# A change to a kernel

A Trainium2 kernel in Tile. Each change is traced through the code before it is run; then its result is given, and at the end why.

## The inputs

From the reference program:

~~~python
D_MODEL = 1024
BATCH = 1
SEQ = 128
DEPTH = 1
DEC_BATCH = 1
DEC_SEQ = 512
PAST_LEN = 128
GRID_W = 64
N_HEADS = 8
HEAD_DIM = 64
V_DIM = 2 * HEAD_DIM
D_ATTN = N_HEADS * 2 * HEAD_DIM
N_POOL_GROUPS = 4
POOL_WINDOWS = (2, 4, 8, 16)
D_POOL = D_MODEL // 2
POOL_GROUP_DIM = D_POOL // N_POOL_GROUPS
D_FF = 2816
CONV_W = 3
ROPE_BASE = 10000.0
Q_BLOCK = 128
EPS = 1e-6
D_IN = D_POOL + 3 * D_ATTN + 2 * D_MODEL
kernel_name = "hybrid_pool_diffattn_prefix_dit_step"
_drawn_inputs = setup_inputs
def setup_inputs(seed: int = 0) -> dict:
    key = jax.random.key(seed)
    ks = jax.random.split(key, 26)
    nrm = jax.random.normal
    f32 = jnp.float32
    return {
        "x_prompt": nrm(ks[0], (BATCH, SEQ, D_MODEL), f32),
        "x_sample": nrm(ks[1], (DEC_BATCH, DEC_SEQ, D_MODEL), f32),
        "cache_k": nrm(ks[2], (DEC_BATCH, DEPTH, PAST_LEN, N_HEADS, 2, HEAD_DIM), f32),
        "cache_v": nrm(ks[3], (DEC_BATCH, DEPTH, PAST_LEN, N_HEADS, V_DIM), f32),
        "c": nrm(ks[4], (DEC_BATCH, D_MODEL), f32),
        "c_ctx": nrm(ks[5], (D_MODEL,), f32),
        "w_ada": nrm(ks[6], (DEPTH, D_MODEL, 6 * D_MODEL), f32) * D_MODEL ** -0.5,
        "b_ada": nrm(ks[7], (DEPTH, 6 * D_MODEL), f32) * 0.01,
        "w_in": nrm(ks[8], (DEPTH, D_MODEL, D_IN), f32) * D_MODEL ** -0.5,
        "w_pool": nrm(ks[9], (DEPTH, N_POOL_GROUPS, POOL_GROUP_DIM, POOL_GROUP_DIM), f32) * POOL_GROUP_DIM ** -0.5,
        "pool_scale": 1.0 + 0.1 * nrm(ks[10], (DEPTH, D_POOL), f32),
        "w_proj_a": nrm(ks[11], (DEPTH, D_POOL, D_MODEL), f32) * D_POOL ** -0.5,
        "w_proj_b": nrm(ks[12], (DEPTH, D_ATTN, D_MODEL), f32) * D_ATTN ** -0.5,
        "w_out": nrm(ks[13], (DEPTH, D_MODEL, D_MODEL), f32) * D_MODEL ** -0.5,
        "lam_q1": nrm(ks[14], (DEPTH, HEAD_DIM), f32) * 0.1,
        "lam_k1": nrm(ks[15], (DEPTH, HEAD_DIM), f32) * 0.1,
        "lam_q2": nrm(ks[16], (DEPTH, HEAD_DIM), f32) * 0.1,
        "lam_k2": nrm(ks[17], (DEPTH, HEAD_DIM), f32) * 0.1,
        "subln_w": 1.0 + 0.1 * nrm(ks[18], (DEPTH, V_DIM), f32),
        "norm1_w": 1.0 + 0.1 * nrm(ks[19], (DEPTH, D_MODEL), f32),
        "norm2_w": 1.0 + 0.1 * nrm(ks[20], (DEPTH, D_MODEL), f32),
        "w_ffn_in": nrm(ks[21], (DEPTH, D_MODEL, 2 * D_FF), f32) * D_MODEL ** -0.5,
        "ffn_conv_w": nrm(ks[22], (DEPTH, CONV_W, D_FF), f32) * CONV_W ** -0.5,
        "ffn_conv_b": nrm(ks[23], (DEPTH, D_FF), f32) * 0.01,
        "w_ffn_out": nrm(ks[24], (DEPTH, D_FF, D_MODEL), f32) * D_FF ** -0.5,
        "final_norm_w": 1.0 + 0.1 * nrm(ks[25], (D_MODEL,), f32),
    }
def setup_inputs(seed=0):
    import zlib
    import numpy as np
    out = dict(_drawn_inputs(seed))
    spreads = {}
    factors = {'b_ada': 3.771,
     'lam_q1': 200.0,
     'ffn_conv_b': 8.0,
     'cache_k': 3.519,
     'cache_v': 3.011,
     'lam_q2': 5.131}
    for name, (base, spread) in spreads.items():
        noise = np.random.default_rng([zlib.crc32(name.encode()), seed]).standard_normal(out[name].shape)
        drawn = base * np.exp(spread * noise) if base else spread * noise
        out[name] = __import__('jax').numpy.asarray(drawn.astype(out[name].dtype))
    for name, factor in factors.items():
        out[name] = (out[name] * factor).astype(out[name].dtype)
    return out
~~~

## The kernel

This version passes the check below. Parts that the changes do not touch are left out, as marked.

~~~python
import math
from contextlib import ExitStack
import numpy as np
import concourse.bass as bass
import concourse.tile as tile
from concourse import mybir
from concourse._compat import with_exitstack
from concourse.masks import make_identity
F32 = mybir.dt.float32
F32R = mybir.dt.float32r
AF = mybir.ActivationFunctionType
ALU = mybir.AluOpType
AX = mybir.AxisListType
PSUM = bass.MemoryType.PSUM
P = 128
D = 1024
KD = D // P
LAT = 512
PRO = 128
TOK = LAT + PRO
HALF = TOK // 2
NT = TOK // P
NH = 8
HD = 64
NG = 4
FF = 2816
# ... lines 27 to 58 left out
def trunk_kernel(ctx: ExitStack, tc: tile.TileContext, a: dict, o: list):
# ... lines 60 to 77 left out
    wpool = ctx.enter_context(tc.tile_pool(name="wpool", bufs=4))
    res = ctx.enter_context(tc.tile_pool(name="res", bufs=1))
# ... lines 80 to 85 left out
        return psS.tile([P, 2, 512], F32, tag="S", name=name)
    def bankP(name):
        return psP.tile([P, 2, 512], F32, tag="P", name=name)
# ... lines 89 to 97 left out
    def wload(src, shape, name, eng=nc.vector):
        n = shape[0] * shape[1]
        raw = wpool.tile([P, 1024], F32, tag="raw", name=f"raw_{name}", bufs=3)
        rv = raw[:, :n]
        nc.sync.dma_start(rv.rearrange("p (a b) -> p a b", a=shape[0]), src)
        hi = wpool.tile([P, 1024], F32R, tag="whi", name=f"whi_{name}")
        lo = wpool.tile([P, 1024], F32R, tag="wlo", name=f"wlo_{name}")
# ... lines 105 to 108 left out
    def wcols(w, c0, ncol, k0, nk, name, eng=nc.vector):
        src = w[k0 * P:(k0 + nk) * P, c0:c0 + ncol].rearrange("(k p) n -> p k n", p=P)
# ... lines 111 to 123 left out
    def mm(out, s, m, start, stop, more=False):
        pin(nc.tensor.matmul(out, s, m, start=start, stop=stop, skip_group_check=more))
# ... lines 126 to 131 left out
    def proj(ps, w, act, nk, c0=0, halves=(0, 1)):
# ... lines 133 to 160 left out
    sc = const.tile([P, 2, KD], F32, tag="silu", name="silu")
# ... lines 162 to 177 left out
    def ada_acc(pool, col, hf, name, tag="acc", part=None):
        c0 = col + hf * 512
# ... lines 180 to 184 left out
            raw = wpool.tile([P, 2, 512], F32, tag="raw", name=f"raw_{name}{hf}{u}", bufs=3)
# ... lines 186 to 196 left out
    def acc_split(acc, name):
        hi = wpool.tile([P, 2, 512], F32R, tag="whi", name=f"bh_{name}")
        lo = wpool.tile([P, 2, 512], F32R, tag="wlo", name=f"bl_{name}")
# ... lines 200 to 207 left out
    def rows_cols(pool, ps):
# ... lines 209 to 212 left out
        pc = bank1("pc_n2")
# ... lines 214 to 219 left out
    def acc_bcast(acc, dst, cols, name):
        hi, lo = acc_split(acc, name)
# ... lines 222 to 230 left out
        nc.scalar.activation(r, ss, AF.Sqrt, bias=eps, scale=1.0 / D)
        nc.vector.reciprocal(r, r)
        return r
    with tc.tile_pool(name="boot", bufs=1, reuse_waits="tile") as boot:
# ... lines 235 to 251 left out
        for ap, r0 in ((a["norm1_w"], V_N1), (a["norm2_w"], V_N2), (a["pool_scale"], V_PS),
                       (a["ffn_conv_b"], V_CB), (a["subln_w"], V_SUB)):
# ... lines 254 to 259 left out
        def ada_load(which, col, q):
            c0 = col + q * 256
# ... lines 262 to 266 left out
            raw = wraw[i] = wpool.tile([P, 1024], F32, tag="raw", name=f"raw_first{i}", bufs=3)
# ... lines 268 to 297 left out
        SS, TURN, SPLIT, SUM, STEP, FIRST = {}, {}, {}, {}, {}, {}
# ... lines 299 to 310 left out
        def x_out(t):
            dst, src = xT[:, :, t * P:(t + 1) * P], TURN[t].rearrange("p b (j n) -> p (b j) n", j=4)
# ... lines 313 to 351 left out
        def h_hi(k):
            for c, sl in SEG:
                pin(nc.scalar.activation(hT[0][:, k, sl], xT[:, k, sl], AF.Identity,
                                         bias=modc["sh1"][:, k, c:c + 1], scale=modc["sc1"][:, k, c:c + 1]))
# ... lines 356 to 365 left out
        def w_lo(i):
            hi, lo = (x.rearrange("p k n -> p (k n)") for x in FIRST[i])
# ... lines 368 to 407 left out
    G, sig = {}, {}
# ... lines 409 to 411 left out
        ps = bank2(f"ps_g{i}{j}")
        proj(ps, gate_load(j, i), hT, KD)
        G[j, i] = ps
# ... lines 415 to 430 left out
    with tc.tile_pool(name="att", bufs=2, reuse_waits="tile") as att:
        cos = hp_.tile([P, LAT], F32, tag="u2", name="cos")
        sin = hp_.tile([P, LAT], F32, tag="u3", name="sin")
        CK, CV = {}, {}
        def cache_load(kind, i):
            src, dst, n = {"ck": (cache_k, CK, 2), "cv": (cache_v, CV, 1)}[kind]
# ... lines 437 to 469 left out
        def q_part(h, ps=None, bank=bankP):
# ... lines 471 to 482 left out
        def MAPS(pair):
            lo, hi = slice(0, HD), slice(HD, P)
# ... lines 485 to 491 left out
        def between(h, bank=bankS):
            ps = bank(f"mx{h}")
            if 0 <= h < NH:
                tr(ps[:, 0, :P], Y[h][:, LAT:TOK])
            if h + 1 < NH:
                tr(ps[:, 0, P:2 * P], CK[(h + 1) // 2][:, (h + 1) % 2 * P:((h + 1) % 2 + 1) * P])
            for b in range(2):
                for i, x in enumerate(SQ.get(h - 2, ())):
                    c = 32 * b + h - 2
                    mm(ps[:40, 1, :HALF], onecol[:, 39 - c:79 - c], x[:, b * HALF:(b + 1) * HALF],
                       b + i == 0, b + i == 2)
            if 0 <= h < NH:
                nk = att.tile([P, P], F32, tag="nk", name=f"nk{h}", bufs=1)
                nc.scalar.copy(nk, ps[:, 0, :P])
                nc.gpsimd.dma_start(nck[:, h * P:(h + 1) * P], nk)
            if h + 1 < NH:
                k_split(h + 1, ps[:, 0, P:2 * P], slice(0, P))
            if h == 2:
                nc.vector.tensor_copy(ssq, ps[:40, 1, :HALF])
            elif h > 2:
                nc.vector.tensor_tensor(ssq, ssq, ps[:40, 1, :HALF], ALU.add)
        def k_part(h, ps=None):
            if ps is None:
                w = weights("k", h)
                ps = bankP(f"psk{h}")
                yield from proj_steps(ps, w, hT)
            y = rope(ps, f"k{h}", 1.0)
            k_split(h, y, slice(P, KEYS))
# ... lines 520 to 522 left out
        def v_part(hp):
            w = weights("v", hp)
            c0 = hp * 256
# ... lines 526 to 530 left out
            nc.vector.tensor_tensor(vp[1][0][:, 0, :], CV[hp], f(vp[0][0][:, 0, :]), ALU.subtract)
            for j, ts in enumerate(((0, 1), (2, 3), (4,))):
                pair = bank1(f"psv{hp}{j}").rearrange("p (t n) -> p t n", t=2)
                for t in ts:
                    for k in range(KD):
# ... lines 536 to 538 left out
                        mm3(pair[:, t % 2, :], hh, hl, wh[:, k % 4, :], wl[:, k % 4, :], k == 0, k == KD - 1)
                        if k % 2 and (t, k) != (ts[-1], KD - 1):
                            yield
                ps, vh, vl = pair[:, :len(ts), :], vp[0][j + 1], vp[1][j + 1]
                if j == 2:
                    nv = att.tile([P, 256], F32, tag="nk", name=f"nv{hp}", bufs=1)
                    nc.scalar.copy(nv, ps[:, 0, :])
                    nc.gpsimd.dma_start(ncv[:, c0:c0 + 256], nv)
                nc.scalar.copy(vh, ps)
                nc.vector.tensor_tensor(vl, ps, f(vh), ALU.subtract)
                if j < 2:
                    yield True
        def scores(out, h, m, q0, k0, n):
            qd, ql = Q[h]
            k = K[h][m]
            mm(out, qd[m][:, q0:q0 + P], k[:, k0:k0 + n], True, False)
            mm(out, ql[m][:, q0:q0 + P], k[:, k0:k0 + n], False, True)
        def attend(h, t, m):
# ... lines 557 to 569 left out
            for i, s, n, bufs in maps:
                nc.vector.tensor_reduce(nm[:, i:i + 1], s, AX.XY, ALU.max, negate=True)
                p = att.tile([P, n], F32, tag=f"p{i}{n}", name=f"p{i}_{name}", bufs=bufs)
                nc.scalar.activation(p.rearrange("p (b n) -> p b n", b=s.shape[1]), s, AF.Exp,
                                     bias=nm[:, i:i + 1], accum_out=z[:, i:i + 1])
# ... lines 575 to 578 left out
                nc.vector.tensor_tensor(z[:, 1:2], z[:, 1:2], neglam, ALU.mult)
                nc.scalar.activation(p, p, AF.Copy, scale=z[:, 1:2])
                nc.vector.scalar_tensor_tensor(A[h, t], A[h, t], z[:, 0:1], p, ALU.mult, ALU.add)
        def turned(h, i):
            k0 = 2 * i
            pt = bankS(f"pat{h}{k0}")
            for i in range(2):
                if k0 + i < 5:
                    for t in range(4):
                        tr(pt[:, i, t * P:(t + 1) * P], A[h, t][:, (k0 + i) * P:(k0 + i + 1) * P])
            if k0 == 4:
                tr(pt[:, 1, :P], A[h, 4])
            th = att.tile([P, 2, 512], F32R, tag="th", name=f"th{h}{k0}")
            tl = att.tile([P, 2, 512], F32R, tag="tl", name=f"tl{h}{k0}")
            if k0 < 4:
                nc.scalar.copy(th, pt)
                nc.vector.tensor_tensor(tl, pt, f(th), ALU.subtract)
            else:
                fl = "p b n -> p (b n)"
                nc.scalar.copy(th.rearrange(fl)[:, :TOK], pt.rearrange(fl)[:, :TOK])
                nc.vector.tensor_tensor(tl.rearrange(fl)[:, :TOK], pt.rearrange(fl)[:, :TOK],
                                        f(th.rearrange(fl)[:, :TOK]), ALU.subtract)
            TT[h, k0] = pt, th, tl
        def values(h, i):
            vh, vl = V[h // 2]
            vc = slice((h % 2) * P, (h % 2 + 1) * P)
            if i == 0:
                PO[h] = bank1(f"po{h}")
            po, k0 = PO[h], 2 * i
            pt, th, tl = TT[h, k0]
            for i in range(2):
                kt = k0 + i
                if kt < 5:
                    mm3(po, vh[kt][:, vc], vl[kt][:, vc], th[:, i, :], tl[:, i, :], kt == 0, kt == 4)
            if k0 < 4:
# ... lines 614 to 618 left out
            sq = att.tile([P, TOK], F32, tag="rsh", name=f"sq{h}")
            nc.gpsimd.tensor_tensor(sq, oraw[:, h, :], oraw[:, h, :], ALU.mult)
            sh = att.tile([P, TOK], F32R, tag="th", name=f"sqh{h}")
            sl = att.tile([P, TOK], F32R, tag="tl", name=f"sql{h}")
            nc.scalar.copy(sh, sq)
            nc.vector.tensor_tensor(sl, sq, f(sh), ALU.subtract)
            SQ[h] = sh, sl
        def u_load(g):
            return wcols(w_in, COL_U + g * P, P, 0, KD, f"u{g}")
        def u_part(g):
            w = weights("u", g)
            ps = bankP(f"psu{g}")
            yield from proj_steps(ps, w, hT)
# ... lines 632 to 637 left out
        def u_pool(g):
# ... lines 639 to 641 left out
            for i in range(g + 1):
                s2 = att.tile([P, PADW], F32, tag="rsh", name=f"s{g}{i}")
                eng.tensor_tensor(s2[:, :n - step], s[:, :n - step], s[:, step:n], ALU.add)
                s, n, step = s2, n - step, step * 2
            hw = 2 ** g
            e2 = att.tile([P, 2, 2, 8], F32, tag="edge", name=f"edge{g}")
# ... lines 648 to 650 left out
            for q, e, m, c in edges:
                eng.tensor_tensor(e2[:, q, e, :m], s[:, c - hw:c - hw + m], rcp[:, g, e, :m], ALU.mult)
                eng.tensor_tensor(e2[:, q, e, :m], e2[:, q, e, :m], u[:, c:c + m], ALU.subtract)
            for q, n, base in seqs:
                nc.vector.scalar_tensor_tensor(u[:, base:base + n], s[:, base - hw:base - hw + n], 0.5 / hw,
                                               u[:, base:base + n], ALU.mult, ALU.subtract)
            for q, e, m, c in edges:
                eng.tensor_copy(u[:, c:c + m], e2[:, q, e, :m])
        Q, K, V, Y, Z, A, TT, PO, SQ = {}, {}, {}, {}, {}, {}, {}, {}, {}
# ... lines 660 to 675 left out
        def project(b, n):
            while n:
                gen = queue[b][0]
                if next(gen, gen) is gen:
                    queue[b].pop(0)
                n -= 1
        def step(h, op):
# ... lines 683 to 685 left out
            elif op[-1] in queue:
                project(op[-1], int(op[:-1] or 1))
            elif kind == "S":
                attend(h, i // 10, i % 10)
            elif kind == "T":
                turned(h - 1, i)
            elif kind == "P":
                values(h - 1, i)
            elif kind == "m":
                u_pool(i)
            else:
                between(NH + 1 if kind == "z" else h)
        QL = [[att.tile([P, TOK], F32R, tag=f"ql{i}{m}", name=f"ql{i}{m}", bufs=1) for m in range(2)] for i in range(2)]
# ... lines 699 to 707 left out
        between(-1, lambda name: bank1(name).rearrange("p (o n) -> p o n", o=1))
# ... lines 709 to 730 left out
    with ExitStack() as mctx:
        mrg = mctx.enter_context(tc.tile_pool(name="mrg", bufs=1, reuse_waits="tile"))
        on = [mrg.tile([P, NH, TOK], F32R, tag=f"on{i}", name=f"on{i}") for i in range(2)]
        mix = [mrg.tile([P, NG, TOK], F32R, tag=f"mix{i}", name=f"mix{i}") for i in range(2)]
        tmp = mctx.enter_context(tc.tile_pool(name="mtmp", bufs=4, reuse_waits="tile"))
        with tc.tile_pool(name="pmix", bufs=1, reuse_waits="tile") as pmx:
            praw = wpool.tile([P, 1024], F32, tag="raw", name="pick_raw", bufs=3)
# ... lines 738 to 743 left out
            def head_scales():
                rr = ssq
                nc.scalar.activation(rr, ssq, AF.Sqrt, bias=eps[:40], scale=1.0 / P)
                nc.vector.reciprocal(rr, rr)
                nc.scalar.copy(rh, rr)
                nc.vector.tensor_tensor(rl, rr, f(rh), ALU.subtract)
            def head_norm(h):
                y = pmx.tile([P, TOK], F32, tag="t0", name=f"on32_{h}", bufs=2)
                for b in range(2):
                    bs = slice(b * HALF, (b + 1) * HALF)
                    pr = bank1(f"pr{h}{b}")
                    for i, s in enumerate((rh, rl)):
                        mm(pr[:, :HALF], pick[32 * b:32 * b + NH, h, :], s[32 * b:32 * b + NH, :], i == 0, i == 1)
                    nc.vector.scalar_tensor_tensor(y[:, bs], oraw[:, h, bs], sub8, pr[:, :HALF],
                                                   ALU.mult, ALU.mult)
                nc.scalar.copy(on[0][:, h, :], y)
                (nc.gpsimd if h % 2 else nc.vector).tensor_tensor(on[1][:, h, :], y, f(on[0][:, h, :]), ALU.subtract)
            def u_split(g):
                ph = pmx.tile([P, 1, TOK], F32R, tag="t5", name=f"ph{g}", bufs=1)
                pl = pmx.tile([P, 1, TOK], F32R, tag="t6", name=f"plo{g}", bufs=1)
                for o0, n, base in ((0, LAT, 8), (LAT, PRO, 24 + LAT)):
                    uv = U[g][:, base:base + n]
                    nc.scalar.copy(ph[:, 0, o0:o0 + n], uv)
                    nc.gpsimd.tensor_tensor(pl[:, 0, o0:o0 + n], uv, f(ph[:, 0, o0:o0 + n]), ALU.subtract)
                U[g] = ph, pl
            def u_mix(g):
                (wh, wl), (ah, al) = wp, U[g]
                ps_ = vcol[:, V_PS + g:V_PS + g + 1]
                for b in range(2):
                    bs = slice(b * HALF, (b + 1) * HALF)
                    pm = bank1(f"pm{g}{b}")[:, :HALF]
                    mm3(pm, wh[:, g, :], wl[:, g, :], ah[:, 0, bs], al[:, 0, bs], True, True)
                    nc.scalar.activation(mix[0][:, g, bs], pm, AF.Copy, scale=ps_)
                    nc.vector.scalar_tensor_tensor(mix[1][:, g, bs], pm, ps_, f(mix[0][:, g, bs]),
                                                   ALU.mult, ALU.subtract)
# ... lines 779 to 781 left out
            for op in MIX.split():
                if op[-1] == "g":
                    gate_steps(int(op[:-1]))
                elif op[0] == "u":
                    u_split(int(op[1]))
                elif op[0] == "m":
# ... lines 788 to 795 left out
        mg = [(res, res2)[i].tile([P, KD, TOK], F32R, tag=f"r{2 + i}", name=f"mg{i}") for i in range(2)]
        def ada_later():
            ps = None
            for which, col in (("sh2", 3 * D), ("sc2", 4 * D), ("g1", 2 * D)):
                for hf in range(2):
                    for acc in ada_acc(accp, col, hf, which):
                        yield
                    if which == "g1":
                        yield from acc_bcast(acc, [acc[:, c, :] for c in range(2)], slice(0, 512), f"g1{hf}")
# ... lines 805 to 809 left out
                if which == "sc2":
                    yield from rows_cols(tmp, ps)
        g1 = []
        later = ada_later()
        wpa = None
        pinned[0] = True
        for j in range(KD):
            def more(n):
                for _ in range(n if j else 0):
                    next(later, None)
            ga, gb = sig[j, 0], sig[j, 1]
            wpb = wcols(w_pb, j * P, P, 0, KD, f"pb{j}")
            pb = bank2(f"psyb{j}")
            proj(pb, wpb, on, KD)
            nc.vector.tensor_tensor(two(gb), two(gb), pb[:, :, :HALF], ALU.mult)
            more(1)
            if j % 2 == 0:
                wpa = wcols(w_pa, j * P, 256, 0, NG, f"pa{j}")
            pa = bank2(f"psya{j}")
            proj(pa, wpa, mix, NG, c0=(j % 2) * P)
            nc.vector.tensor_tensor(two(ga), two(ga), pa[:, :, :HALF], ALU.mult)
            more(1)
            if j + 2 < KD:
                gate_proj(j + 2, 0)
                more(1)
                gate_proj(j + 2, 1)
            nc.vector.tensor_tensor(ga, ga, gb, ALU.add)
            nc.scalar.copy(mg[0][:, j, :], ga)
            nc.vector.tensor_tensor(mg[1][:, j, :], ga, f(mg[0][:, j, :]), ALU.subtract)
            if j + 2 < KD:
                sig[j + 2, 0], sig[j + 2, 1] = gate_sig(j + 2, 0), gate_sig(j + 2, 1)
                more(2)
    pairs.close()
    psF = ctx.enter_context(tc.tile_pool(name="psF", bufs=6, space=PSUM, reuse_waits="tile"))
    def banks(name):
        return [psF.tile([P, 512], F32, tag="F", name=f"{name}{x}") for x in "AC"]
    tail = ctx.enter_context(tc.tile_pool(name="tail", bufs=1, reuse_waits="tile"))
    x2 = [tail.tile([P, D], F32, tag=f"x2_{t}", name=f"x2_{t}") for t in range(NT)]
    h2 = mg
    hx = [tail.tile([P, 12, HALF], F32R, tag=f"hx{i}", name=f"hx{i}") for i in range(2)]
    def h_block(p):
# ... lines 851 to 861 stand in the diff
        c0 = u * FF + i * P
        nc.sync.dma_start(raw, w_fi[:, c0:c0 + P].rearrange("(k p) n -> p k n", p=P))
    def sums(i, b, dst=None):
        ra, ru = R[i, 0], R[i, 1]
        s = S[i, b] = dst if dst is not None else pools["ffn"].tile([P, KD, P], F32, tag="s", name=f"s{b}_{i}")
        if b == 0:
            pool.tensor_tensor(s[:, :4, :], ru[:, :4, :], ru[:, 4:, :], ALU.add)
            pool.tensor_tensor(s[:, 4:, :], s[:, :4, :], ra[:, :4, :], ALU.subtract)
        else:
# ... lines 871 to 881 stand in the diff
        LOW[i, n] = w[1], src, w[0]
    LOW = {}
    def lo(i, n, eng=dve):
        l, src, h = LOW.pop((i, n))
        step = 4 if eng is pool else l.shape[1]
        for k in range(0, l.shape[1], step):
            eng.tensor_tensor(l[:, k:k + step, :], src[:, k:k + step, :], f(h[:, k:k + step, :]), ALU.subtract)
    def hilo(i, n, eng=dve):
        hi(i, n)
        lo(i, n, eng)
    def product(i, *ps):
        for p in ps:
            if p == 1:
                PS[i] = banks(f"pf{i}")
# ... lines 896 to 906 stand in the diff
    def add2(i):
        dve.tensor_tensor(AV[i][:, :HALF], AV[i][:, :HALF], PB.pop(i), ALU.add)
# ... lines 909 to 914 stand in the diff
        dve.tensor_tensor(C22[i], C22[i], PS[i][0][:, :HALF], ALU.add)
    def add3(i):
        dve.tensor_tensor(AV[i][:, HALF:], AV[i][:, HALF:], PS[i][1][:, :HALF], ALU.add)
    def conv(i):
        av = AV.pop(i)
        cv = CVS[i] = pools["ffn"].tile([P, TOK], F32, tag="cv", name=f"cv{i}")
        w = [vcol[:, V_CW + j * NF + i:V_CW + j * NF + i + 1] for j in range(3)]
        act.activation(cv, av, AF.Identity, bias=vcol[:, V_CB + i:V_CB + i + 1], scale=w[1])
        for s0, s1 in ((0, LAT), (LAT, TOK)):
            dve.scalar_tensor_tensor(cv[:, s0 + 1:s1], av[:, s0:s1 - 1], w[0], cv[:, s0 + 1:s1], ALU.mult, ALU.add)
            dve.scalar_tensor_tensor(cv[:, s0:s1 - 1], av[:, s0 + 1:s1], w[2], cv[:, s0:s1 - 1], ALU.mult, ALU.add)
    def silu(i):
        act.activation(CVS[i], CVS[i], AF.Silu)
    def glu2(i):
# ... lines 929 to 934 stand in the diff
    with tc.tile_pool(name="wo", bufs=1, reuse_waits="tile") as wo:
        for t in range(NT):
# ... lines 937 to 943 stand in the diff
            raw = wpool.tile([P, 1024], F32, tag="raw", name=f"raw_wo{k}", bufs=3)
            nc.sync.dma_start(raw, w_out[k * P:(k + 1) * P, :])
            if k >= 5:
                woB[k] = [(wpool, wo)[k == 5].tile([P, 1024], F32R, tag=t, name=f"{t}_wo{k}") for t in ("whi", "wlo")]
# ... lines 948 to 954 stand in the diff
            ss = wo.tile([P, 2], F32, tag="ss", name=f"ss2_{t}", bufs=4)
            def half(b):
                bs = slice(b * 512, (b + 1) * 512)
                dve.tensor_tensor(y[:, bs], ps[b], g1[b][:, t // 4, :], ALU.mult)
                dve.tensor_tensor(x2[t][:, bs], x2[t][:, bs], y[:, bs], ALU.add)
                act.activation(y[:, bs], x2[t][:, bs], AF.Square, accum_out=ss[:, b:b + 1])
            order = [(k, (b,)) for b in range(2) for k in range(KD)] if by_half else [(k, (0, 1)) for k in range(KD)]
            for n, (k, bs) in enumerate(order):
                for i, (s, m) in enumerate(((0, 0), (0, 1), (1, 0))):
                    for b in bs:
                        mm(ps[b], mg[s][:, k, ts], wo_of(m, k)[:, b * 512:(b + 1) * 512],
                           k == 0 and i == 0, k == KD - 1 and i == 2)
                yield n
                if n == KD - 1 and by_half:
# ... lines 969 to 975 stand in the diff
            dve.reciprocal(r, r)
            dve.tensor_scalar(y[:, :512], x2[t][:, :512], r, None, ALU.mult)
            act.activation(y[:, 512:], x2[t][:, 512:], AF.Copy, scale=r)
        def split_to(his, los, src, eng=dve):
            act.copy(his, src)
# ... lines 981 to 987 stand in the diff
                    tr(pt[:, j * P:(j + 1) * P], y[:, (4 * q + j) * P:(4 * q + j + 1) * P])
                for j in range(4):
# ... lines 990 to 1023 stand in the diff
        first = [out_steps(t) for t in range(2)]
        for g in first:
            for _ in range(4):
                next(g)
        each(first[0])
        for _ in range(4):
            next(first[1])
# ... lines 1031 to 1077 stand in the diff
    def gate2():
        for hf in range(2):
            for acc in ada_acc(ffn, 5 * D, hf, "g2", "s", "yr"):
                yield
            yield from acc_bcast(acc, g2, slice(hf * 512, hf * 512 + 512), f"g2{hf}")
            if hf == 0:
                yield
    sqs = ffn.tile([P, NT, 4], F32, tag="sqs", name="sqs", bufs=1)
    def finish(t, pieces):
        zs, c0 = [], 512
        for n, ps in enumerate(pieces):
            cs = slice(c0, c0 + ps.shape[-1])
            c0 = cs.stop
            y = ffn.tile([P, 512], F32, tag="yr", name=f"yr11{t}{n}")[:, :ps.shape[-1]]
            nc.vector.tensor_tensor(y, ps, g2[t // 4][:, cs], ALU.mult)
            nc.vector.tensor_tensor(x2[t][:, cs], x2[t][:, cs], y, ALU.add)
            nc.scalar.activation(ps, x2[t][:, cs], AF.Square, accum_out=sqs[:, t, 1 + n:2 + n])
            nc.vector.tensor_tensor(y, x2[t][:, cs], fws[0][:, cs], ALU.mult)
            zs.append((y, cs))
            if n < len(pieces) - 1:
                nc.vector.tensor_tensor(sqs[:, t, 0:1], sqs[:, t, 0:1], sqs[:, t, 1 + n:2 + n], ALU.add)
        n = len(pieces)
        nc.vector.tensor_scalar(sqs[:, t, 0:1], sqs[:, t, 0:1], 1.0 / D, EPS, ALU.mult, ALU.add)
        r = ffn.tile([P, 1], F32, tag="rstd", name=f"rstd_n3_{t}", bufs=4)
        nc.scalar.activation(r, sqs[:, t, n:n + 1], AF.Sqrt, bias=sqs[:, t, 0:1], scale=1.0 / D)
        nc.vector.reciprocal(r, r)
        for y, cs in zs:
            nc.vector.tensor_scalar(x2[t][:, cs], y, r, None, ALU.mult)
        nc.sync.dma_start(y_rows(t)[:, 512:], x2[t][:, 512:])
        nc.scalar.activation(x2[t][:, :512], x2[t][:, :512], AF.Copy, scale=r)
        nc.scalar.dma_start(y_rows(t)[:, :512], x2[t][:, :512])
    fws = []
    def out2_steps(g, hook):
        first, size = GROUPS[g]
        final = g == len(GROUPS) - 1
        todo, W = [], {}
        for hf in range(2):
            blocks = [[(u, min(2, size - u))] for u in range(0, size, 2)]
            if final and hf == 1:
                blocks = [[(0, 1)]] + [[(u, 2)] for u in range(1, size, 2)]
                blocks = blocks[:-3] + [sum(blocks[-3:], [])]
            todo += [(hf, blk, blk is blocks[-1]) for blk in blocks]
        def fetch(n):
            if n == len(todo):
                if not final:
                    prepare(first + size)
# ... lines 1124 to 1126 left out
            for u, m in blk:
                wh, wl = wcols(w_fo, hf * 512, 512, first + u, m, f"fo{g}{hf}{u}")
                for j in range(m):
                    W[n][u + j] = wh[:, j, :], wl[:, j, :]
        if final:
            fws.append(ffn.tile([P, D], F32, tag="s", name="fw"))
            nc.gpsimd.dma_start(fws[0], a["final_norm_w"].unsqueeze(0).broadcast_to([P, D]))
        fetch(0)
        for n, (hf, blk, ends) in enumerate(todo):
            last = final and hf == 1
            hs = slice(hf * 512, hf * 512 + 512)
            if blk[0][0] == 0:
                acc = [[x] for i in range(2) for x in banks(f"acc{g}{hf}{i}")]
                order = (0, 1, 4, 2, 3)
                if last:
                    acc[3] = [bank1(f"acc{g}{hf}3")]
                    acc.append([bank1(f"acc{g}{hf}40")[:, :256],
                                psF.tile([P, 512], F32, tag="F", name=f"acc{g}{hf}41")[:, :256]])
                    order = range(NT)
# ... lines 1146 to 1149 left out
            w = W.pop(n)
            for i, t in enumerate(order):
                ts = slice(t * P, (t + 1) * P)
                for b, ps in enumerate(acc[t]):
                    m = ps.shape[-1]
                    for j, (wh, wl) in w.items():
                        gh, gl = GT[first + j]
                        mm3(ps, gh[:, ts], gl[:, ts], wh[:, b * m:(b + 1) * m], wl[:, b * m:(b + 1) * m],
                            j == 0, j == size - 1)
                hook(hf, ends, i)
            if not ends:
                yield
                continue
            for t in order:
                if last:
# ... lines 1165 to 1167 left out
                nc.vector.tensor_tensor(y, acc[t][0], g2[t // 4][:, hs], ALU.mult)
                nc.vector.tensor_tensor(x2[t][:, hs], x2[t][:, hs], y, ALU.add)
                if final:
                    y = ffn.tile([P, 512], F32, tag="yr", name=f"sq3_{t}")
                    nc.scalar.activation(y, x2[t][:, hs], AF.Square, accum_out=sqs[:, t, 0:1])
                    nc.gpsimd.tensor_tensor(x2[t][:, hs], x2[t][:, hs], fws[0][:, hs], ALU.mult)
    def prepare(i):
        load(i, 0)
        load(i, 1)
        sums(i, 0)
        hilo(i, 1)
        sums(i, 1)
        hilo(i, 2)
        hilo(i, 4)
        load(i + 1, 0)
        hilo(i, 3)
        load(i + 1, 1)
    def cycle(i, first, end):
        j, n = (i - 1 if i > first else None), (i + 1 if i < end else None)
        def do(tile, op, *args):
            if tile is not None:
                op(tile, *args)
        product(i, 1, 2)
        do(j, lambda j: product(j, 7))
        do(j, add3)
        do(j - 1 if j is not None and j > first else None, glo)
        do(j, conv)
        copy1(i)
        do(n, sums, 0)
        do(n, hi, 2)
        add2(i)
        do(j, add7)
        do(n, lo, 2)
        do(j, silu)
        do(j, glu2)
        do(n, hi, 1)
        product(i, 5)
        do(n, sums, 1)
        copy5(i)
        do(n, lo, 1)
        do(n, hi, 4)
        do(n, lo, 4)
        product(i, 6)
        if i + 2 <= end:
            load(i + 2, 0)
        copy6(i)
        do(n, hi, 3)
        do(j, lambda j: product(j, 4))
        do(j, glu1)
        do(n, lo, 3)
        product(i, 3)
        if i + 2 <= end:
            load(i + 2, 1)
    def gates_of(g):
        first, size = GROUPS[g]
        G2 = [res.tile([P, 8, TOK], F32R, tag=f"r{i}", name=f"g{g}{i}") for i in range(2)]
# ... lines 1224 to 1282 stand in the diff
        if g == 0:
# ... lines 1284 to 1291 stand in the diff
        silu(end)
        def hook(hf, ends, i):
            if g == 0 and (ends and i in (0, 2)):
                next(later, None)
        out2 = out2_steps(g, hook)
        next(out2)
        product(end, 7)
        add7(end)
        glu2(end)
        next(out2)
        product(end, 4)
        glu1(end)
        glo(end)
        while True:
            for _ in range(2 if g == 0 else 0):
                next(later, None)
            if next(out2, out2) is out2:
                break
_INS = ["x_prompt", "x_sample", "cache_k", "cache_v", "c", "c_ctx", "w_ada", "b_ada", "w_in", "w_pool",
        "pool_scale", "w_proj_a", "w_proj_b", "w_out", "lam_q1", "lam_k1", "lam_q2", "lam_k2", "subln_w",
        "norm1_w", "norm2_w", "w_ffn_in", "ffn_conv_w", "ffn_conv_b", "w_ffn_out", "final_norm_w"]
_OUTS = [(1, PRO, D), (1, LAT, D), (1, 1, PRO, NH, 2, HD), (1, 1, PRO, NH, P)]
def kernel(**inputs):
    import concourse.bacc as _bacc
    from concourse.bass_utils import run_bass_kernel_spmd as _run
    nc = _bacc.Bacc("TRN2", target_bir_lowering=False, num_devices=1,
                     dynamic_dma_scratch_size=4096)
    arrays, args = {}, {}
    host = {n: np.ascontiguousarray(inputs[n]) for n in _INS}
    host.update(shape_constants())
    for n, v in host.items():
        arrays[f"in_{n}_dram"] = v
        args[n] = nc.dram_tensor(f"in_{n}_dram", v.shape, mybir.dt.from_np(v.dtype), kind="ExternalInput").ap()
    outs = [nc.dram_tensor(f"out_{i}_dram", s, F32, kind="ExternalOutput").ap() for i, s in enumerate(_OUTS)]
    with tile.TileContext(nc, schedule_with_timeline_sim=True) as tc:
        trunk_kernel(tc, args, outs)
    r = _run(nc, [arrays], core_ids=[0])
    return tuple(r.results[0][f"out_{i}_dram"] for i in range(len(_OUTS)))
~~~

## The check

Each version is built for the chip and then run in the instruction-level simulator with its race detector on. The run must end, and the outputs must be finite and agree with the reference within bounds. A version can fail by a data race, a semaphore race, a deadlock, NaN or inf, wrong values, a read of memory that it has not written, or a refusal by the build. The simulator fills memory that was never written with NaN and refuses most reads of bytes that still belong to an earlier tile. Tile gives a tile its slot at its first write; tiles of one tag take their slots in the order in which the code first writes them, while other ready work may be reordered; a deadlock over slots is found when the kernel is built. The race detector takes semaphore waits and drains, with what follows from them, as order. Queue order serves between TensorE's matmuls and transposes, except in the row-tile case below; on another engine it does not order a compute instruction's write after an earlier compute instruction's read, whatever the distance. It also counts as data races, when nothing orders them, two engines on one PSUM bank and 32-partition quadrant, reads included; two matmuls from different row tiles of one tiling mode into one bank and quadrant; and two Pool instructions in which different Q7 cores both read or both write the same 16 partitions, the cores being counted from each operand's start partition. A wait on an engine's compute instruction covers its earlier compute instructions. Most reads of SBUF or PSUM bytes last written under another tensor's name are refused, padding included.

## Change 1, to the kernel above

~~~diff
--- before.py
+++ after.py
@@ -851,11 +851,13 @@
         if p in (6, 7, 4):
             k0 = {6: 0, 7: 4, 4: 8}[p]
             return [x[:, k0:k0 + 4, :] for x in hx]
-        k0, c0 = {1: (0, 0), 2: (4, 0), 3: (4, HALF), 5: (0, HALF)}[p]
+        k0, c0 = {1: (0, 0), 2: (4, 0), 3: (4, HALF), 5: (0, HALF), "Q": (0, 0), "D": (4, 0),
+                  "E": (0, HALF), "F": (4, HALF), "G": (0, HALF), "H": (4, HALF)}[p]
         return [x[:, k0:k0 + 4, c0:c0 + HALF] for x in h2]
     GROUPS = ((0, 8), (8, 7), (15, 7))
     FIRST = [g[0] for g in GROUPS]
-    R, S, W2, PS, PB, AV, C22, CVS, GT = {}, {}, {}, {}, {}, {}, {}, {}, {}
+    DIRECT = 2
+    R, S, W2, PS, PB, PD, AV, C22, CVS, GT = {}, {}, {}, {}, {}, {}, {}, {}, {}, {}
     pools = {}
     def load(i, u, dst=None):
         raw = R[i, u] = dst if dst is not None else wpool.tile([P, KD, P], F32, tag="raw", name=f"raw_f{'au'[u]}{i}", bufs=3)
@@ -871,11 +873,14 @@
             pool.tensor_tensor(s[:, :4, :], ra[:, 4:, :], S[i, 0][:, 4:, :], ALU.subtract)
             pool.tensor_tensor(s[:, 4:, :], ra[:, :4, :], ru[:, :4, :], ALU.subtract)
     def hi(i, n):
-        src = {1: lambda: R[i, 0], 2: lambda: S[i, 0], 3: lambda: S[i, 1], 4: lambda: R[i, 1][:, 4:, :]}[n]()
-        if n < 4:
+        src = {1: lambda: R[i, 0], 2: lambda: S[i, 0], 3: lambda: S[i, 1], 4: lambda: R[i, 1][:, 4:, :],
+               5: lambda: R[i, 1]}[n]()
+        if n != 4:
             w = [wpool.tile([P, KD, P], F32R, tag=t, name=f"{t}_f{n}_{i}") for t in ("whi", "wlo")]
-            for p, k0 in zip(((1, 2), (5, 6), (3, 7))[n - 1], (0, 4)):
-                W2[i, p] = [x[:, k0:k0 + 4, :] for x in w]
+            for k0, ps in zip((0, 4), {1: ((1, "E"), (2, "F")), 2: ((5,), (6,)), 3: ((3,), (7,)),
+                                       5: (("Q", "G"), ("D", "H"))}[n]):
+                for p in ps:
+                    W2[i, p] = [x[:, k0:k0 + 4, :] for x in w]
         else:
             w = W2[i, 4] = [pools["ffn"].tile([P, 4, P], F32R, tag=t, name=f"{t}_{i}") for t in ("uh", "ul")]
         act.copy(w[0], src)
@@ -896,11 +901,15 @@
             pa, pc = (x[:, :HALF] for x in PS[i])
             if p == 2:
                 PB[i] = bank1(f"pb{i}")[:, :HALF]
-            out = {1: pa, 6: pa, 7: pa, 4: pa, 5: pc, 3: pc, 2: PB.get(i)}[p]
+            elif p == "D":
+                PD[i] = psF.tile([P, 512], F32, tag="F", name=f"pd{i}")[:, :HALF]
+            out = {1: pa, 6: pa, 7: pa, 4: pa, 5: pc, 3: pc, 2: PB.get(i), "Q": pc, "D": PD.get(i),
+                   "E": pa, "F": pa, "G": pc, "H": pc}[p]
             (wh, wl), (ah, al) = W2.pop((i, p)), h_block(p)
             for k in range(4):
                 for n, (w, x) in enumerate(((wh, ah), (wh, al), (wl, ah))):
-                    mm(out, w[:, k, :], x[:, k, :], p in (1, 2, 5) and k + n == 0, k == 3 and n == 2, p in (6, 7, 4, 3))
+                    mm(out, w[:, k, :], x[:, k, :], p in (1, 2, 5, "Q", "D") and k + n == 0, k == 3 and n == 2,
+                       p not in (1, 2, 5, "Q", "D"))
     def copy1(i, dst=None):
         AV[i] = dst if dst is not None else pools["ffn"].tile([P, TOK], F32, tag="av", name=f"av{i}")
         act.copy(AV[i][:, :HALF], PS[i][0][:, :HALF])
@@ -909,6 +918,11 @@
     def copy5(i, dst=None):
         C22[i] = dst if dst is not None else pools["ffn"].tile([P, HALF], F32, tag="c22", name=f"c22_{i}")
         act.copy(C22[i], PS[i][1][:, :HALF])
+    def addD(i):
+        dve.tensor_tensor(C22[i], C22[i], PD.pop(i), ALU.add)
+    def glu_direct(i):
+        dve.tensor_tensor(CVS[i][:, :HALF], CVS[i][:, :HALF], C22.pop(i), ALU.mult)
+        dve.tensor_tensor(CVS[i][:, HALF:], CVS[i][:, HALF:], PS.pop(i)[1][:, :HALF], ALU.mult)
     def copy6(i):
         act.copy(AV[i][:, HALF:], PS[i][0][:, :HALF])
     def add7(i):
@@ -929,6 +943,8 @@
         dve.tensor_tensor(CVS[i][:, HALF:], CVS[i][:, HALF:], C22.pop(i), ALU.mult)
     def glu1(i):
         dve.tensor_tensor(CVS[i][:, :HALF], CVS[i][:, :HALF], PS.pop(i)[0][:, :HALF], ALU.mult)
+        ghi(i)
+    def ghi(i):
         act.copy(GT[i][0], CVS[i])
     def glo(i):
         dve.tensor_tensor(GT[i][1], CVS.pop(i), f(GT[i][0]), ALU.subtract)
@@ -937,7 +953,7 @@
             nc.sync.dma_start(x2[t], x_rows(t))
         woA = [res.tile([P, 5, D], F32R, tag=f"r{i}", name=f"woA{i}") for i in range(2)]
         woB = {}
-        h1 = wo.tile([P, KD, HALF], F32, tag="h1", name="h1")
+        hall = wo.tile([P, KD, TOK], F32, tag="hall", name="hall")
         def wo_of(i, k):
             return woA[i][:, k, :] if k < 5 else woB[k][i]
         for k in range(KD):
@@ -948,7 +964,7 @@
             nc.scalar.copy(wo_of(0, k), raw)
             nc.vector.tensor_tensor(wo_of(1, k), raw, f(wo_of(0, k)), ALU.subtract)
         Y2 = {}
-        def out_steps(t, by_half=False):
+        def out_steps(t, by_half=False, before=None, between=None):
             ts = slice(t * P, (t + 1) * P)
             ps = banks(f"pso{t}")
             y = Y2[t] = wo.tile([P, D], F32, tag="y", name=f"y{t}")
@@ -969,7 +985,11 @@
                     half(0)
             if not by_half:
                 half(0)
+            if before:
+                before()
             half(1)
+            if between:
+                between()
             dve.tensor_scalar(ss[:, 0:1], ss[:, 0:1], 1.0 / D, EPS, ALU.mult, ALU.add)
             r = wo.tile([P, 1], F32, tag="rstd", name=f"rstd_n2_{t}", bufs=4)
             act.activation(r, ss[:, 1:2], AF.Sqrt, bias=ss[:, 0:1], scale=1.0 / D)
@@ -981,7 +1001,6 @@
             eng.tensor_tensor(los, src, f(his), ALU.subtract)
         def modulate(t):
             c, ts, y = t // 4, slice(t * P, (t + 1) * P), Y2[t]
-            h32 = h1[:, :, ts] if t < 2 else wo.tile([P, KD, P], F32, tag="h32", name=f"h32_{t}", bufs=1)
             for q in range(2):
                 pt = bank1(f"pt2_{t}{q}")
                 for j in range(4):
@@ -990,34 +1009,29 @@
                     kk = 4 * q + j
                     src, s_, b_ = pt[:, j * P:(j + 1) * P], modc["sc2"][:, kk, c:c + 1], modc["sh2"][:, kk, c:c + 1]
                     if q:
-                        act.activation(h32[:, kk, :], src, AF.Identity, bias=b_, scale=s_)
+                        act.activation(hall[:, kk, ts], src, AF.Identity, bias=b_, scale=s_)
                     else:
-                        dve.tensor_scalar(h32[:, kk, :], src, s_, b_, ALU.mult, ALU.add)
-            lead = max(0, min(P, HALF - t * P))
-            if lead:
-                if t == 2:
-                    pool.tensor_copy(h1[:, :, 2 * P:HALF], h32[:, :, :lead])
-                cs = slice(t * P, t * P + lead)
-                split_to(h2[0][:, :, cs], h2[1][:, :, cs], h32[:, :, :lead])
-            n = P - lead
-            if not n:
+                        dve.tensor_scalar(hall[:, kk, ts], src, s_, b_, ALU.mult, ALU.add)
+            yield
+            c0, c1 = max(t * P, HALF), (t + 1) * P
+            if t * P < HALF:
+                cs = slice(t * P, min(c1, HALF))
+                split_to(h2[0][:, :, cs], h2[1][:, :, cs], hall[:, :, cs])
+            if c0 >= c1:
                 return
-            c0 = t * P + lead - HALF
-            cs, c2 = slice(c0, c0 + n), slice(HALF + c0, HALF + c0 + n)
-            b12, b22 = h32[:, :4, lead:], h32[:, 4:, lead:]
-            e = wo.tile([P, 16, P], F32, tag="e", name=f"e{t}", bufs=1)
-            e1, e2, e3, e4 = (e[:, 4 * i:4 * i + 4, :n] for i in range(4))
-            dve.tensor_tensor(e1, b12, h1[:, :4, cs], ALU.subtract)
-            dve.tensor_tensor(e2, b22, e1, ALU.subtract)
-            split_to(h2[0][:, :4, c2], h2[1][:, :4, c2], e1)
+            c2, b12 = slice(c0, c1), hall[:, :4, c0:c1]
+            dve.tensor_tensor(b12, b12, hall[:, :4, c0 - HALF:c1 - HALF], ALU.subtract)
+            split_to(h2[0][:, :4, c2], h2[1][:, :4, c2], b12)
             yield
-            split_to(hx[0][:, :4, cs], hx[1][:, :4, cs], e2)
-            split_to(h2[0][:, 4:, c2], h2[1][:, 4:, c2], b22)
-            yield
-            pool.tensor_tensor(e3, b22, b12, ALU.subtract)
-            pool.tensor_tensor(e4, h1[:, 4:, cs], e2, ALU.subtract)
-            yield
-            split_to(hx[0][:, 4:, cs], hx[1][:, 4:, cs], e[:, 8:, :n], dve if t == NT - 1 else pool)
+            split_to(h2[0][:, 4:, c2], h2[1][:, 4:, c2], hall[:, 4:, c2])
+        def blocks(n):
+            b11, b21, e1, b22 = (hall[:, k:k + 4, c:c + HALF] for c in (0, HALF) for k in (0, 4))
+            e = EB[n] = spare[1][:, 2 * n:2 * n + 2, :].rearrange("p j n -> p (j n)").rearrange("p (k n) -> p k n", n=HALF)
+            x, y = ((b22, e1), (b21, EB.get(0)), (EB.get(0), b11))[n]
+            dve.tensor_tensor(e, x, y, ALU.subtract)
+            k0 = (0, 8, 4)[n]
+            split_to(hx[0][:, k0:k0 + 4, :], hx[1][:, k0:k0 + 4, :], e)
+        EB = {}
         pinned[0] = True
         warm2 = wo.tile([P, 1], F32, tag="warm2", name="warm2")
         act.activation(warm2, g1[1][:, 1, 0:1], AF.Sqrt, bias=eps, scale=0.0)
@@ -1031,47 +1045,49 @@
         each(modulate(0))
         each(first[1])
         for t in range(2, NT):
-            if t == NT - 1:
+            last = t == NT - 1
+            if last:
                 load(0, 0)
+                load(0, 1)
                 load(1, 0)
-                load(2, 0)
-            for n in out_steps(t, True):
-                if n == (11, 5, 6)[t - 2]:
+            for n in out_steps(t, True, last and (lambda: hi(1, 1)), last and (lambda: lo(1, 1))):
+                if n == (11, 9, 9)[t - 2]:
                     rest = modulate(t - 1)
+                    next(rest)
                     next(rest, None)
-                    next(rest, None)
-                elif n == (15, 9, 15)[t - 2]:
+                elif n == (15, 13, 10)[t - 2]:
                     each(rest)
-                if t == NT - 1 and n in (1, 3):
-                    hilo(n // 2, 1, pool)
-                elif t == NT - 1 and n == 13:
-                    hi(2, 1)
+                if last and n == 1:
+                    hilo(0, 1)
+                elif last and n == 4:
+                    hilo(0, 5)
+                    load(1, 1)
         spare = [res.tile([P, 8, TOK], F32, tag=f"r{i}", name=f"spare{i}") for i in range(2)]
-        def room(i, j):
-            return spare[i][:, j:j + 2, :].rearrange("p j n -> p (j n)")[:, :D].rearrange("p (k n) -> p k n", n=P)
-        load(0, 1, room(0, 0))
-        load(1, 1, room(1, 0))
+        product(0, 1, 2)
+        copy1(0, spare[0][:, 0, :])
         act.activation(warm2, eps, AF.Silu)
-        lo(2, 1, pool)
-        product(0, 1, 2)
-        product(1, 1)
-        copy1(0, spare[0][:, 7, :])
         add2(0)
-        sums(0, 0, room(0, 2))
         rest = modulate(NT - 1)
         next(rest)
-        product(2, 1)
-        product(1, 2)
-        hilo(0, 2)
-        sums(0, 1, room(1, 2))
+        hilo(1, 5)
+        product(0, "Q", "D")
+        copy5(0, spare[0][:, 2, :HALF])
+        addD(0)
+        load(2, 0)
+        load(2, 1)
+        product(1, 1, 2)
+        copy1(1, spare[0][:, 1, :])
         next(rest)
-        product(2, 2)
-        product(0, 5)
-        copy5(0, spare[1][:, 7, :HALF])
-        product(0, 6)
-        next(rest)
-        hilo(0, 3)
+        add2(1)
         each(rest)
+        product(1, "Q", "D")
+        copy5(1, spare[0][:, 3, :HALF])
+        addD(1)
+        blocks(0)
+        product(0, "E", "F")
+        copy6(0)
+        blocks(1)
+        blocks(2)
     actx.close()
     ffn = pools["ffn"] = ctx.enter_context(tc.tile_pool(name="ffn", bufs=2, reuse_waits="tile"))
     g2 = [ffn.tile([P, D], F32, tag=f"g2_{c}", name=f"g2_{c}", bufs=1) for c in range(2)]
@@ -1224,59 +1240,29 @@
         for j in range(size):
             GT[first + j] = [x[:, j, :] for x in G2]
     def start():
-        load(2, 1)
-        sums(1, 0)
-        sums(1, 1)
-        copy6(0)
-        hilo(1, 2)
-        copy1(1)
-        add2(1)
-        hilo(0, 4)
-        product(0, 3, 7)
-        add3(0)
+        sums(2, 0)
         conv(0)
-        hi(1, 3)
-        add7(0)
-        lo(1, 3)
-        product(1, 5, 6)
+        silu(0)
+        hilo(2, 1)
         load(3, 0)
-        copy5(1)
-        silu(0)
-        glu2(0)
+        product(0, "G", "H")
+        gates_of(0)
+        glu_direct(0)
+        ghi(0)
+        sums(2, 1)
+        product(1, "E", "F")
         copy6(1)
-        copy1(2)
-        add2(2)
-        sums(2, 0)
-        sums(2, 1)
-        hilo(1, 4)
-        hilo(2, 2)
-        product(0, 4)
-        load(3, 1)
-        gates_of(0)
-        glu1(0)
-        hilo(2, 3)
-        product(1, 3, 7)
-        add3(1)
         glo(0)
         conv(1)
-        add7(1)
         silu(1)
-        glu2(1)
-        sums(3, 0)
-        sums(3, 1)
-        hilo(3, 1)
-        product(2, 5, 6)
-        copy5(2)
-        hilo(3, 2)
-        copy6(2)
-        product(1, 4)
-        glu1(1)
+        hilo(2, 2)
+        load(3, 1)
+        product(1, "G", "H")
+        glu_direct(1)
+        ghi(1)
         hilo(2, 4)
-        hilo(3, 4)
-        load(4, 0)
-        hilo(3, 3)
-        product(2, 3)
-        load(4, 1)
+        hilo(2, 3)
+        glo(1)
     later = gate2()
     for g, (first, size) in enumerate(GROUPS):
         end = first + size - 1
@@ -1284,8 +1270,8 @@
             start()
         else:
             gates_of(g)
-        for i in range(3 if g == 0 else first, end + 1):
-            cycle(i, first, end)
+        for i in range(DIRECT if g == 0 else first, end + 1):
+            cycle(i, DIRECT if g == 0 else first, end)
         add3(end)
         glo(end - 1)
         conv(end)
~~~

### Trace

1. The hunks, in the diff's order.
 - `h_block`: new keys Q, D, E, F, G, H over `h2`; `DIRECT = 2`; dict `PD`.
 - `hi`: kind 5 takes all of `R[i, 1]`; kind 1 also registers E and F. Tags `whi`/`wlo`.
 - `product`: bank `pd{i}` from psF for D; Q, G, H go to `pc`, E, F to `pa`.
 - New `addD`, `glu_direct`, `ghi`; `glu1` calls `ghi`.
 - `h1`, `h32`, `e` give way to `hall` [P, 8, 640].
 - `out_steps`: two hooks around `half(1)`.
 - `modulate`: writes `hall`, makes e1 in place, yields sooner. `blocks(n)` fills `hx` through `spare[1]`.
 - Tile t=4 loop: new loads and hilo calls. Afterwards `AV[0]`, `AV[1]`, `C22[0]`, `C22[1]` lie in `spare[0]` rows 0, 1, 2, 3.
 - `start()` is rewritten, with `gates_of(0)` early; the cycles begin at 2.

2. Is the direct algebra right? `h2` holds b11 and b21 in its first 320 columns, and e1 = b12 - b11 and b22 in the last 320. `pa` after key 1 is Wa[:4]·b11; E adds Wa[:4]·e1 and gives Wa[:4]·b12; F adds Wa[4:]·b22. Wa[4:]·b21 goes to `PB`, so it never enters the second half. `copy1` plus `add2` give the first half. `pc` works the same way with Q, G, H, and D goes to `PD`. Start flags stand on 1, 2, 5, Q and D only, and each of those opens its own bank's group. E to H accumulate where the bits are set, which the Trainium skill's page on PSUM (Partial Sum Buffer) describes for a matmul without first_mm. Values are right.

3. Is `blocks` right? The comprehension order is c outer, k inner: b11, b21, e1, b22. n=0: b22-e1 = e2 into `hx` 0:4. n=1: b21-e2 into 8:12. n=2: e2-b11 = b22-b12 into 4:8. `h_block` reads 6→0, 7→4, 4→8, and the old code placed e2, e3, e4 there. Shape: 2·640 = 1280 = 4·320. It matches.

4. `modulate` trips. t=0: columns 0:128, c0 = 320 ≥ 128, return after the split. t=2: split of 256:320, then e1 on 320:384 from `hall` 0:64. t=4: 512:640 from 192:320, all written by tiles 1 and 2. The bare `next(rest)` right after a `modulate` call always meets the first yield, and the one before `add2(1)` meets tile 4's second. With t=1 the second call ends the generator and the default absorbs it. `product(0, 1, 2)` reads `h2` 0:320, complete after `modulate(2)`. Clean.

5. Weight slots, four each of `whi` and `wlo`: wo6, wo7, f1_0, f5_0. f1_1 needs wo6, whose last matmul precedes `before()`. f5_1 needs wo7, likewise. f1_2 in `start` needs f1_0, whose E, F products are already issued; f2_2 needs f5_0, freed by `product(0, "G", "H")`. f3_2 needs f1_1, freed by `product(1, "E", "F")`. No cycle.

6. Raw slots, three: R00, R01, R10; R11 takes R00 after `hilo(0, 1)`; R20 takes R01; R21 takes R10 after `lo(1, 1)`; R30 takes R11; R31 takes R20 after both sums and `hilo(2, 1)`. These come in a workable order.

7. psF, six banks: pf0 (2), pd0, pf1 (2), pd1. pd0 is free after `addD(0)`, and the pso banks are free by then. `pf2` comes in cycle 2, after `PS.pop(0)`. It fits.

8. SBUF in pool wo: `hall` takes 20480 bytes against 10240 + 4096 + 8192 = 22528 before, so the pool shrinks. `addD` and `glu_direct` have one PSUM input each, which VectorE may take.

9. Now the life of `spare[0]`. It has tag `r0` in `res`, bufs=1. `gates_of(0)` creates `G2` with `tag=f"r{i}"`, so `G2[0]` needs the same single slot at its first write. Which write is that? `ghi(0)`: `act.copy(GT[i][0], CVS[i])`, with `GT[0][0]` = `G2[0][:, 0, :]`. The slot comes free only once every accessor of `spare[0]` is done.

10. Which accessors of `spare[0]` follow `ghi(0)` in `start()`? `AV[1]` came from `copy1(1, spare[0][:, 1, :])` and `C22[1]` from `copy5(1, spare[0][:, 3, :HALF])`. After `ghi(0)` come `copy6(1)`, which writes `AV[1][:, HALF:]`; `conv(1)`, which reads `AV[1]`; and `glu_direct(1)`, which reads `C22.pop(1)`. So `ghi(0)` waits for three later operations. That the rows differ (0 against 1 and 3) does not help, since the slot is one tile.

11. Can the later work overtake? `copy6(1)` is on `act` as `ghi(0)` is. `conv(1)` stands on `dve` behind `glo(0)`, which reads `GT[0][0]` and so needs `ghi(0)`. If either engine keeps code order, the circle closes: `ghi(0)` → release of `spare[0]` → `copy6(1)` / `conv(1)` → `ghi(0)`. The definitions of `act`, `dve` and `pin` are left out. Printed signs of a fixed order are `pinned[0] = True` before this part, `pin(...)` around matmuls and around an activation, and the use of `act`/`dve` beside plain `nc.scalar`/`nc.vector`. With no such order, ready work could pass and `ghi(0)` would only come late.

12. Does the old order show the same shape? There `gates_of(0)` and `glu1(0)` stand after `hilo(1, 4)`, the last read of `room(1, 0)`, after `hilo(0, 4)`, and after `glu2(0)` and `conv(0)`. Tile 1 had its `av` and `c22` in ffn. No accessor of either spare followed, so the circle is new. `spare[1]` for `G2[1]` is finished with `blocks(2)` and is not at fault.

13. Remaining: cycle(2, 2, 7) has no j. Cycle 3 skips `glo(1)` because 2 > 2 is false, and `start` does it. The leftover E, F entries in `W2` are harmless.

14. Weighing: values, `PSUM` groups and weight slots hold. The one fault is the slot wait of `G2[0]` on `spare[0]`, whose later users sit behind it on the ordered ACT and DVE streams. The forecast is a deadlock over slots, found when the kernel is built. The residual doubt is the unseen definition of the wrappers.

Verdict before the run: it deadlocks (chance of passing: 9 in 100).

### Result

The version deadlocked.

~~~text
DeadlockException: Deadlock detected!
Tile raw_fa4_7017 (needed by I-7018, InstDMACopy from kernel.py::865) is waiting for a slot of tag 'raw' of pool 'wpool' (bufs=3); all of that tag's slots are held by raw_fa3_6834, raw_fu2_6715, raw_fu3_6905.
Tile g00_6860 (needed by I-6864, InstTensorCopy from kernel.py::121) is waiting for a slot of tag 'r0' of pool 'res' (bufs=1); all of that tag's slots are held by spare0_6632.
Tile s0_3_6972 (needed by I-6973, InstTensorTensor from kernel.py::121) is waiting for a slot of tag 's' of pool 'ffn' (bufs=2); all of that tag's slots are held by s0_2_6820, s1_2_6865.
If the tiles on a line above must be live at the same time, raise bufs= for their tag or give some of them another tag.
  line 1312, in kernel: with tile.TileContext(nc, schedule_with_timeline_sim=True) as tc:
~~~

## Trying a fix

Steps 9 to 11 found it: g00_6860, tag r0 of res, bufs=1, waits for spare0_6632. The waits of raw_fa4_7017 and s0_3_6972 likely follow from that stall. The repair tried here puts G2[0]'s first write after tile 1's last use of spare[0], in glu_direct(1).

~~~diff
--- before.py
+++ after.py
@@ -1247,11 +1247,8 @@
         load(3, 0)
         product(0, "G", "H")
-        gates_of(0)
         glu_direct(0)
-        ghi(0)
         sums(2, 1)
         product(1, "E", "F")
         copy6(1)
-        glo(0)
         conv(1)
         silu(1)
@@ -1260,4 +1257,7 @@
         product(1, "G", "H")
         glu_direct(1)
+        gates_of(0)
+        ghi(0)
+        glo(0)
         ghi(1)
         hilo(2, 4)
~~~

Every accessor of spare[0] now precedes ghi(0), so r0 can be released. CVS[0] lives longer, but ffn gives cv two slots and the third such tile is first written in cycle 3, after glo(0). PSUM, raw and weight orders stay as they were; pf2 still follows glu_direct(0). G2[1] is first written after blocks(2). The residual risk is a fault after the stall, in values, space or order, that the deadlock hid. Chance of passing: 85 in 100.

The patched version passed the check.

The run confirms that moving `gates_of(0)`, `ghi(0)` and `glo(0)` behind `glu_direct(1)` ends the deadlock for the check; the patched version was not run on a chip. No run tested the three moves separately. The patch cures the fault and gives up the early split of tile 0's gate beside tile 1's work. Untested, rows 6 and 7 of `spare[1]` could hold `AV[1]` and `C22[1]`, with only `glo(0)` moved.

## Why change 1 failed

The rule comes from the stated behaviour of Tile: a tile takes its slot at its first write, and a one-slot tag is free only after every accessor of the earlier tile, whichever rows it touched. Before the change, `spare[0]` held only tile 0's data, whose last use was written before `glu1(0)`, and tile 1's accumulators came from `ffn`.

On a chip. The build stops while the instructions are being ordered, so no program exists and nothing reaches a chip.

The trace in hindsight. The forecast was right. Steps 9 and 10 decided it and hold: one slot for `r0`, with later users of `spare[0]` still to come. Step 11 rested on left-out lines, "The definitions of `act`, `dve` and `pin` are left out", and inferred a kept order from signs such as `pinned[0] = True`. The result settles that doubt as far as the outcome goes: the uses of `spare[0]` that `ghi(0)` waits for did not all get ahead of it. Other ready work did: `s1_2_6865` and `raw_fu3_6905`, which the code first writes after `ghi(0)`, already hold slots in the messages. The patched version supports steps 2 to 5 on values and weight slots, since it passes with the lines of steps 2 to 4 unchanged and the weight requests in the same order.

To carry over. When a change parks data in a borrowed single-slot tile, list every later read and write of any part of it, and check that none of them has to wait, through engine order or through data, for the first write of the next tile on that tag.
